# A change to a kernel

A Trainium2 kernel in Tile. Each change is traced through the code before it is run; then its result is given, and at the end why.

## The inputs

From the reference program:

~~~python
D_MODEL = 2048
BATCH = 1
SEQ = 512
DEPTH = 1
DEC_BATCH = 8
DEC_SEQ = 4
PAST_LEN = 2048
PAGE_SIZE = 128
ATTN_WIDTH = D_MODEL // 2
HEAD_DIM = 64
N_HEADS = ATTN_WIDTH // HEAD_DIM
DILATED_PATTERNS = ((128, 1), (512, 4), (2048, 16))
MAX_WINDOW = max(w for w, _ in DILATED_PATTERNS)
POOL_WIDTH = D_MODEL - ATTN_WIDTH
POOL_WINDOWS = (2, 4, 8, 16)
N_POOL_GROUPS = len(POOL_WINDOWS)
POOL_GROUP_WIDTH = POOL_WIDTH // N_POOL_GROUPS
POOL_HIST = max(POOL_WINDOWS) - 1
MIX_WIDTH = ATTN_WIDTH + POOL_WIDTH
IN_WIDTH = 4 * ATTN_WIDTH + 2 * POOL_WIDTH
BLOCK = 128
EPS = 1e-6
ATTN_SCALE = HEAD_DIM ** -0.5
kernel_name = "hymba_dilated_window_pool_hybrid_step"
_drawn_inputs = setup_inputs
def setup_inputs(seed: int = 0) -> dict:
    key = jax.random.key(seed)
    ks = jax.random.split(key, 12)
    buf = min(MAX_WINDOW, PAST_LEN)
    f32 = jnp.float32
    x_prompt = jax.random.normal(ks[0], (BATCH, SEQ, D_MODEL), f32)
    x_sample = jax.random.normal(ks[1], (DEC_BATCH, DEC_SEQ, D_MODEL), f32)
    cache_k = jax.random.normal(ks[2], (DEPTH, DEC_BATCH, buf, N_HEADS, HEAD_DIM), f32)
    cache_v = jax.random.normal(ks[3], (DEPTH, DEC_BATCH, buf, N_HEADS, HEAD_DIM), f32)
    state_pool = jax.random.normal(ks[4], (DEPTH, DEC_BATCH, POOL_HIST, POOL_WIDTH), f32)
    norm_g = 1.0 + 0.02 * jax.random.normal(ks[5], (DEPTH, D_MODEL), f32)
    w_in = jax.random.normal(ks[6], (DEPTH, D_MODEL, IN_WIDTH), f32) * D_MODEL ** -0.5
    w_pool = jax.random.normal(ks[7], (DEPTH, N_POOL_GROUPS, POOL_GROUP_WIDTH, POOL_GROUP_WIDTH), f32) * POOL_GROUP_WIDTH ** -0.5
    pool_scale = 1.0 + 0.02 * jax.random.normal(ks[8], (DEPTH, POOL_WIDTH), f32)
    w_out = jax.random.normal(ks[9], (DEPTH, MIX_WIDTH, D_MODEL), f32) * MIX_WIDTH ** -0.5
    final_norm_g = 1.0 + 0.02 * jax.random.normal(ks[10], (D_MODEL,), f32)
    return {"x_prompt": x_prompt, "x_sample": x_sample, "cache_k": cache_k, "cache_v": cache_v,
            "state_pool": state_pool, "norm_g": norm_g, "w_in": w_in, "w_pool": w_pool,
            "pool_scale": pool_scale, "w_out": w_out, "final_norm_g": final_norm_g}
def setup_inputs(seed=0):
    import zlib
    import numpy as np
    out = dict(_drawn_inputs(seed))
    spreads = {}
    factors = {'norm_g': 2.737, 'pool_scale': 8.0, 'final_norm_g': 2.863}
    for name, (base, spread) in spreads.items():
        noise = np.random.default_rng([zlib.crc32(name.encode()), seed]).standard_normal(out[name].shape)
        drawn = base * np.exp(spread * noise) if base else spread * noise
        out[name] = __import__('jax').numpy.asarray(drawn.astype(out[name].dtype))
    for name, factor in factors.items():
        out[name] = (out[name] * factor).astype(out[name].dtype)
    return out
~~~

## The kernel

This version passes the check below. Lines that stand in the diff are not repeated here, as marked.

~~~python
from contextlib import ExitStack
import numpy as np
import concourse.bass as bass
import concourse.tile as tile
from concourse import mybir
from concourse._compat import with_exitstack
F32 = mybir.dt.float32
F32R = mybir.dt.float32r
AF = mybir.ActivationFunctionType
ALU = mybir.AluOpType
AX = mybir.AxisListType
PSUM = bass.MemoryType.PSUM
D = 2048
NP = 512
NB, NS = 8, 4
NT = NP + NB * NS
HALF = NT // 2
DT = D // 128
W = 1024
ROWS = 2048
EPS = 1e-6
# ... lines 22 to 27 stand in the diff
C_OH = 964
C_RC = 996
# ... lines 30 to 40 stand in the diff
    late = ExitStack()
    ctx.enter_context(late)
# ... lines 43 to 66 stand in the diff
    gcol = c[:, C_G:C_G + DT]
    order = []
    for p in range(8):
        order += [("q", p), ("k", p), ("v", p), ("g", p)]
    for g in range(4):
        order += [("u", 2 * g), ("u", 2 * g + 1), ("p", 2 * g), ("p", 2 * g + 1)]
    base = {"q": 0, "k": 8, "v": 16, "g": 24, "u": 32, "p": 40}
    gpe = 2048 // GS
    src = []
    for kind, i in order:
        src += [w_in[base[kind] + i, :, a * GS:(a + 1) * GS] for a in range(gpe)]
    n_in = len(src)
# ... lines 79 to 88 stand in the diff
            wL[n] = wp.tile([128, GS], F32R, name="wL", bufs=2)
            act.activation(wH[n], raw[n], AF.Copy)
            dve.tensor_tensor(wL[n], raw[n], wH[n].bitcast(F32), ALU.subtract)
    w_load(0)
    xH = [per.tile([128, NT], F32R, name=f"xH{d}") for d in range(DT)]
    xL = [per.tile([128, NT], F32R, name=f"xL{d}") for d in range(DT)]
    acc = at.tile([128, NT], F32, name="acc", tag="sil", bufs=2)
    rstd = per.tile([128, NT], F32, name="rstd")
    xr = {}
    def x_load(d):
        xr[d] = at.tile([128, NT], F32, name="xr", tag="PT", bufs=3)
        sp.dma_start(xr[d], xT[:, d, :])
    def x_split(d):
        act.activation(xH[d], xr[d], AF.Copy, scale=gcol[:, d:d + 1])
        dve.scalar_tensor_tensor(xL[d], xr[d], gcol[:, d:d + 1], xH[d].bitcast(F32), ALU.mult, ALU.subtract)
# ... lines 104 to 110 stand in the diff
    pool.memset(ones, 1.0)
    exph = per.tile([128, 1], F32, name="exph")
    pool.memset(exph, -0.5)
    zero = per.tile([128, 1], F32, name="zero")
    pool.memset(zero, 0.0)
    def pow_rstd(dst, s, n):
        pool.tensor_scalar(dst, s, 1.0 / D, EPS, op0=ALU.mult, op1=ALU.add)
        pool.tensor_tensor(dst, dst, exph[:n].to_broadcast(list(dst.shape)), ALU.pow)
    def rstd_rows():
        b = bank()
        for t in range(5):
            n = 128 if t < 4 else 32
            pe.matmul(b[:n, t:t + 1], acc[:, 128 * t:128 * t + n], ones, start=True, stop=True)
        r5 = per.tile([128, 5], F32, name="r5")
        dve.memset(r5, 1.0)
        dve.tensor_copy(r5[:, 0:4], b[:, 0:4])
        dve.tensor_copy(r5[:32, 4:5], b[:32, 4:5])
        pow_rstd(r5, r5, 128)
        b2 = bank()
        for t in range(4):
            pe.transpose(b2[:, 128 * t:128 * t + 128], r5[:, t:t + 1].to_broadcast([128, 128]), ident)
        dve.tensor_copy(rstd[:, 0:512], b2)
        b3 = bank()
# ... lines 134 to 140 stand in the diff
    PA = per.tile([128, 412], F32, name="PA")
    pool.memset(PA, 0.0)
    pr = {}
# ... lines 144 to 155 stand in the diff
    def scaled(ps, neg=None, tag="zr", bufs=2):
        z = slot(tag, bufs)
        for h in range(2):
            s = slice(h * HALF, (h + 1) * HALF)
            if neg is None:
                dve.tensor_tensor(z[:, s], ps[h], rstd[:, s], ALU.mult)
            else:
                dve.scalar_tensor_tensor(z[:, s], ps[h], neg, rstd[:, s], ALU.mult, ALU.mult)
        return z
    def sample_rows(z):
        b = bank()
        pe.transpose(b[0:32, 0:128], z[:, NP:NT], ident)
# ... lines 168 to 192 stand in the diff
            o, n = 64 * s, 64 - 64 * s
# ... lines 194 to 252 stand in the diff
                S = bank()
# ... lines 254 to 306 stand in the diff
        else:
            sp.dma_start(t[0:96], cache[b, 1536:1920, cols].rearrange("(a r) e -> a r e", r=4))
            t2 = sa.tile([128, 256], F32, name="kvc", bufs=2)
            sp.dma_start(t2, cache[b, 1920:2048, cols])
            kvt[n] = (t, t2)
    def kv_store(n):
        Q, kv, b, h = halves[n]
        out = (ks, vs)[kv]
        cols = slice(256 * Q, 256 * Q + 256)
        t = kvt[n]
        if h == 0:
            sp.dma_start(out[b, 0:1520, cols].rearrange("(a r) e -> a r e", r=16)[:, 12:16, :], t[0][1:96])
# ... lines 319 to 432 stand in the diff
        hist[cb] = at.tile([128, NB, 15], F32, name="hist", bufs=2)
        sp.dma_start(hist[cb].rearrange("p b t -> p (b t)"), stT[:, 120 * cb:120 * cb + 120])
    def ev_u(cb, ps):
        g = cb // 2
        w = 2 << g
        U = slot("qS", 2)
# ... lines 439 to 464 stand in the diff
                                 US[:, :, 15:19], ALU.mult, ALU.subtract)
# ... lines 466 to 488 stand in the diff
            pH, pL = pg[g][k]
            ws = slice(256 * k + 128 * d, 256 * k + 128 * d + 128)
            for n, (a, b) in enumerate(((h, pH), (h, pL), (l, pH))):
# ... lines 492 to 504 stand in the diff
    evac = {"q": ev_q, "k": ev_k, "v": ev_v, "g": ev_g, "u": ev_u, "p": ev_p}
    bulk = []
    for b in range(NB):
        for a in range(6):
            for s_, d_ in ((ck, ks), (cv, vs)):
                lo = 256 * a
# ... lines 511 to 516 stand in the diff
                sp.dma_start(*bulk[bulk_n[0]])
                bulk_n[0] += 1
    mixH, mixL = {}, {}
    def mix_split(e, k):
        m = mixA[e] if e < 8 else mixP[e - 8]
        mixH[e] = per.tile([128, NT], F32R, name=f"xH{k}")
# ... lines 523 to 529 stand in the diff
    w_split(0)
    last = len(order) - 1
    spg = 16 // gpe
    for eb, (kind, i) in enumerate(order):
        ps = [pm.tile([128, 512], F32, name="mm")[:, :HALF] for _ in range(2)]
        for d in range(DT):
            n, r = divmod(eb * DT + d, spg)
            if eb == 0:
                if d + 2 < DT:
                    x_load(d + 2)
                x_split(d)
            if r == 0:
                w_load(n + 2)
                w_split(n + 1)
            ws = slice(128 * r, 128 * r + 128)
            for m, (a, b) in enumerate(((wH[n], xH[d]), (wH[n], xL[d]), (wL[n], xH[d]))):
                for h in range(2):
                    pe.matmul(ps[h], a[:, ws], b[:, h * HALF:(h + 1) * HALF], start=(d == 0 and m == 0),
                              stop=(d == DT - 1 and m == 2))
            if eb == 0 and d == DT - 1:
                kv_advance(0)
# ... lines 551 to 586 stand in the diff
                    pe.matmul(acc5[t], a[:, 128 * t:128 * t + 128], b[:, ws], start=(e == 0 and m == 0),
                              stop=(e == 15 and m == 2))
            if e % 4 == 3:
                for j in range(4):
                    n2, r2 = divmod(n_in * epg + cc * 16 + e - 3 + j, epg)
                    pe.matmul(acc5[4][32 * j:32 * j + 32], mixS[:, e - 3 + j],
                              raw[n2][:, 512 * r2:512 * r2 + 512], start=(e == 3), stop=(e == 15),
                              skip_group_check=True, tile_position=(0, 32 * j))
        for t in range(4):
            dve.tensor_tensor(xt[t][:, cols], acc5[t], xt[t][:, cols], ALU.add)
# ... lines 597 to 612 stand in the diff
    out = np.zeros((128, C_N), f)
    out[:, C_ID:C_ID + 128] = np.eye(128, dtype=f)
    def nbias(delta):
        n = (delta <= 128).astype(int) + ((delta % 4 == 0) & (delta <= 512)) + ((delta % 16 == 0) & (delta <= 2048))
        n = np.where(delta >= 0, n, 0)
        return np.where(n > 0, -np.log(np.maximum(n, 1)), MASKED).astype(f)
    p = np.arange(128)[:, None]
    out[:, C_NBP:C_NBP + NP] = nbias(384 + p - np.arange(NP)[None, :])
    i = (p // 4) % 4
    row = np.arange(96)[None, :]
    j = np.arange(4)[None, :]
    out[:, C_NBS:C_NBS + 96] = nbias(ROWS + i - (16 * row + i))
    out[:, C_NBS + 96:C_NBS + 192] = nbias(ROWS + i - (1536 + 4 * row + i))
    out[:, C_NBS + 192:C_NBS + 196] = nbias(i - j)
    out[:, C_NBS + 196:C_NBS + 324] = nbias(ROWS + i - (1920 + np.arange(128)[None, :]))
    out[:64, C_OH:C_OH + 32] = (np.arange(64)[:, None] % 32 == np.arange(32)[None, :])
    for g in range(4):
        out[:, C_RC + 16 * g:C_RC + 16 * g + 16] = 1.0 / np.arange(1, 17, dtype=f)
    return out
_OUTS = [("y", (NT, D)), ("kpT", (W, NP)), ("vpT", (W, NP)), ("ppT", (128, 120)), ("ks", (NB, ROWS, W)),
         ("vs", (NB, ROWS, W)), ("psT", (128, 960))]
def kernel(**inputs):
    import concourse.bacc as _bacc
    import concourse.tile as _tile
    from concourse import mybir as _mybir
    from concourse.bass_utils import run_bass_kernel_spmd as _run
    a = {k: np.asarray(v) for k, v in inputs.items()}
    x = np.concatenate([a["x_prompt"].reshape(NP, D), a["x_sample"].reshape(NB * NS, D)])
    cst = _constants()
    cst[:, C_G:C_G + DT] = a["norm_g"].reshape(DT, 128).T
    cst[:, C_PS:C_PS + 8] = a["pool_scale"].reshape(8, 128).T
    ins = {
        "xT": x.T.reshape(DT, 128, NT).transpose(1, 0, 2),
        "xtok": x,
        "ck": a["cache_k"].reshape(NB, ROWS, W),
        "cv": a["cache_v"].reshape(NB, ROWS, W),
        "stT": a["state_pool"].reshape(NB, 15, 8, 128).transpose(3, 2, 0, 1).reshape(128, 960),
        "w_in": a["w_in"].reshape(DT, 128, 48, 128).transpose(2, 1, 0, 3).reshape(48, 128, 2048),
        "w_pool": a["w_pool"].reshape(4, 2, 128, 256).transpose(2, 0, 1, 3).reshape(128, 2048),
        "w_out": a["w_out"].reshape(16, 128, 4, 512).transpose(2, 1, 0, 3).reshape(4, 128, 8192),
        "cst": cst,
        "fg": a["final_norm_g"].reshape(D),
    }
    nc = _bacc.Bacc("TRN2", target_bir_lowering=False, num_devices=1)
    arrays, args = {}, []
    for name, v in ins.items():
        v = np.ascontiguousarray(v)
        arrays[f"in_{name}_dram"] = v
        args.append(nc.dram_tensor(f"in_{name}_dram", v.shape, _mybir.dt.from_np(v.dtype), kind="ExternalInput").ap())
    for name, shape in _OUTS:
        args.append(nc.dram_tensor(f"out_{name}_dram", shape, _mybir.dt.float32, kind="ExternalOutput").ap())
    with _tile.TileContext(nc) as tc:
        kernel_body(tc, *args)
    r = _run(nc, [arrays], core_ids=[0])
    o = {name: r.results[0][f"out_{name}_dram"] for name, _ in _OUTS}
    return (
        o["y"][:NP].reshape(1, NP, D),
        o["y"][NP:].reshape(NB, NS, D),
        np.ascontiguousarray(o["kpT"].T).reshape(1, 1, NP, 16, 64),
        np.ascontiguousarray(o["vpT"].T).reshape(1, 1, NP, 16, 64),
        np.ascontiguousarray(o["ppT"].reshape(128, 8, 15).transpose(2, 1, 0)).reshape(1, 1, 15, W),
        o["ks"].reshape(1, NB, ROWS, 16, 64),
        o["vs"].reshape(1, NB, ROWS, 16, 64),
        np.ascontiguousarray(o["psT"].reshape(128, 8, NB, 15).transpose(2, 3, 1, 0)).reshape(1, NB, 15, W),
    )
~~~

## The check

Each version is built for the chip and then run in the instruction-level simulator with its race detector on. The run must end, and the outputs must be finite and agree with the reference within bounds. A version can fail by a data race, a semaphore race, a deadlock, NaN or inf, wrong values, a read of memory that it has not written, or a refusal by the build. The simulator fills memory that was never written with NaN and refuses most reads of bytes that still belong to an earlier tile. Tile gives a tile its slot at its first write; tiles of one tag take their slots in the order in which the code first writes them, while other ready work may be reordered; a deadlock over slots is found when the kernel is built.

## Change 1, to the kernel above

~~~diff
--- before.py
+++ after.py
@@ -22,6 +22,8 @@
 BIG = 3.0e38
 MASKED = 1.0e30
 GS = 1024
+KV_BUFS = 4
+KV_LAG = 5.0
 C_ID = 0
 C_NBP = 128
 C_NBS = 640
@@ -30,11 +32,43 @@
 C_G = 1060
 C_PS = 1076
 C_N = 1084
+class Paced:
+    def __init__(self, eng, now, cost):
+        self.eng, self.now, self.cost, self.t = eng, now, cost, 0.0
+    def __getattr__(self, name):
+        f = getattr(self.eng, name)
+        def call(*args, **kw):
+            self.t = max(self.t, self.now()) + self.cost(name, args, kw)
+            return f(*args, **kw)
+        return call
+def _free(ap):
+    n = 1
+    for d in ap.shape[1:]:
+        n *= d
+    return n
+def _pe_cost(name, args, kw):
+    n = _free(args[0])
+    if name == "transpose":
+        return 0.11
+    if args[1].dtype == F32R:
+        return max(n, 256) / 2400
+    t = 4 * max(n, 64) / 2400
+    return t / 4 if kw.get("tile_position") is not None else t / (2 if args[1].shape[-1] == 64 else 1)
+def _dve_cost(name, args, kw):
+    n = _free(args[1] if name == "tensor_reduce" else args[0])
+    fast = name in ("tensor_scalar", "tensor_copy") and args[1].space != PSUM
+    return 0.07 + n / (1920 if fast else 960)
+def _act_cost(name, args, kw):
+    return 0.06 if name == "dma_start" else 0.2 + _free(args[0]) / 1200
 @with_exitstack
 def kernel_body(ctx: ExitStack, tc: tile.TileContext, xT, xtok, ck, cv, stT, w_in, w_pool, w_out,
                            cst, fg, y, kpT, vpT, ppT, ks, vs, psT):
     nc = tc.nc
-    pe, act, dve, pool, sp = nc.tensor, nc.scalar, nc.vector, nc.gpsimd, nc.sync
+    sp = nc.sync
+    pe = Paced(nc.tensor, lambda: 0.0, _pe_cost)
+    act = Paced(nc.scalar, lambda: pe.t, _act_cost)
+    dve = Paced(nc.vector, lambda: pe.t, _dve_cost)
+    pool = Paced(nc.gpsimd, lambda: pe.t, lambda name, args, kw: 0.1 + _free(args[0]) / 430)
     ctx.enter_context(tc.manual_schedule())
     per = ctx.enter_context(tc.tile_pool(name="per", bufs=1))
     wp = ctx.enter_context(tc.tile_pool(name="wp", bufs=1))
@@ -43,24 +77,40 @@
     at = late.enter_context(tc.tile_pool(name="at", bufs=1))
     sa = late.enter_context(tc.tile_pool(name="sa", bufs=1))
     pm = late.enter_context(tc.tile_pool(name="pm", bufs=4, space=PSUM))
-    px = late.enter_context(tc.tile_pool(name="px", bufs=3, space=PSUM))
+    px = late.enter_context(tc.tile_pool(name="px", bufs=2, space=PSUM))
     po = late.enter_context(tc.tile_pool(name="po", bufs=1, space=PSUM))
     def bank(shape=(128, 512)):
-        return px.tile(list(shape), F32, name="aux", bufs=3)
+        return px.tile(list(shape), F32, name="aux", bufs=2)
     def slot(tag, bufs, dt=F32, cols=NT):
         return at.tile([128, cols], dt, name=tag, tag=tag, bufs=bufs)
-    tasks = []
-    clock = [0]
-    def spawn(gen, delay=0):
-        tasks.append([clock[0] + delay, gen])
+    tasks, fillers = [], []
+    def spawn(gen, delay=0.0):
+        tasks.append([pe.t + delay, gen])
+    def resume(t):
+        try:
+            w = next(t[1])
+        except StopIteration:
+            return False
+        t[0] = w if callable(w) else pe.t + (w or 0.0)
+        return True
+    def due(t):
+        return t[0]() if callable(t[0]) else t[0] <= pe.t
     def tick():
-        clock[0] += 1
         for t in list(tasks):
-            if t[0] <= clock[0]:
-                try:
-                    t[0] = clock[0] + (next(t[1]) or 1)
-                except StopIteration:
-                    tasks.remove(t)
+            if due(t) and not resume(t):
+                tasks.remove(t)
+        for t in list(fillers):
+            n = 0
+            while n < 4 and due(t):
+                n += 1
+                if not resume(t):
+                    fillers.remove(t)
+                    break
+    def after(*engines):
+        t = max(e.t for e in engines) + 0.25
+        return lambda: pe.t >= t
+    def idle(e, slack=0.2):
+        return lambda: e.t <= pe.t + slack
     c = per.tile([128, C_N], F32, name="cst")
     sp.dma_start(c, cst)
     ident = c[:, C_ID:C_ID + 128]
@@ -79,10 +129,14 @@
     for cc in range(4):
         src += [w_out[cc, :, a * GS:(a + 1) * GS] for a in range(8192 // GS)]
     raw, wH, wL = {}, {}, {}
+    fin = []
     def w_load(n):
         if n < len(src) and n not in raw:
-            raw[n] = wp.tile([128, GS], F32, name="raw", bufs=3)
-            act.dma_start(raw[n], src[n])
+            if n < n_in + 2:
+                raw[n] = wp.tile([128, GS], F32, name="raw", bufs=3)
+            else:
+                raw[n] = fin[0].tile([128, GS], F32, name="raw2", bufs=4)
+            (act if n < n_in else sp).dma_start(raw[n], src[n])
     def w_split(n):
         if n < len(src) and n not in wH:
             wH[n] = wp.tile([128, GS], F32R, name="wH", bufs=2)
@@ -104,7 +158,7 @@
         if d == 0:
             pool.tensor_tensor(acc, xr[d], xr[d], ALU.mult)
         else:
-            sq = at.tile([128, NT], F32, name="sq", tag="P", bufs=2)
+            sq = at.tile([128, NT], F32, name="sq", tag="sc", bufs=2)
             pool.tensor_tensor(sq, xr[d], xr[d], ALU.mult)
             pool.tensor_tensor(acc, acc, sq, ALU.add)
     ones = per.tile([128, 1], F32, name="ones")
@@ -134,7 +188,13 @@
         pe.transpose(b3[:, 0:32], r5[:32, 4:5].to_broadcast([32, 128]), ident[:32, :32])
         dve.tensor_copy(rstd[:, 512:544], b3[:, 0:32])
     mixA = [per.tile([128, NP], F32, name=f"mixA{i}") for i in range(8)]
-    mixP = [per.tile([128, NP], F32, name=f"mixP{i}") for i in range(8)]
+    mixP = {}
+    spare = {"P": (2, 3, 4, 5), "tmp": (6, 7)}
+    used = {"P": 0, "tmp": 0}
+    def lent(name):
+        k = spare[name][used[name] % len(spare[name])]
+        used[name] += 1
+        return per.tile([128, NP], F32, name=name, tag=f"mixP{k}")
     mixS = per.tile([128, 16, 32], F32, name="mixS")
     oh = per.tile([64, 32], F32R, name="oh")
     dve.tensor_copy(oh, c[0:64, C_OH:C_OH + 32])
@@ -144,12 +204,12 @@
     qd = {}
     def quad(Q):
         if Q not in qd:
-            r = sa.tile([64, 256], F32, name="kvnew", bufs=2)
+            r = sa.tile([64, 256], F32, name="kvnew", bufs=3)
             qd[Q] = dict(
                 q=sa.tile([64, 256], F32R, name="qm", bufs=2),
                 k=r[0:32],
                 v=r[32:64],
-                sil=sa.tile([128, 2, 32], F32, name="silS", bufs=2),
+                sil=sa.tile([128, 2, 32], F32, name="silS", bufs=3),
                 ready=set(),
             )
         return qd[Q]
@@ -168,25 +228,35 @@
         return b[0:32, 0:128]
     def ev_q(p, ps):
         z = scaled(ps, -0.125)
+        yield after(dve)
+        yield lambda: scored[0] >= p - 1
+        Q, a = divmod(p, 2)
+        b = sample_rows(z)
         st = []
         for s in range(2):
             o, n = 64 * s, 64 - 64 * s
             t = slot("qS", 2, F32R)
             act.activation(t[o:o + 64, :NP], z[o:o + 64, :NP], AF.Copy)
-            dve.tensor_tensor(t[n:n + 64, :NP], z[o:o + 64, :NP], t[o:o + 64, :NP].bitcast(F32), ALU.subtract)
             st.append(t)
+        yield after(act, pe)
+        for s in range(2):
+            o, n = 64 * s, 64 - 64 * s
+            dve.tensor_tensor(st[s][n:n + 64, :NP], z[o:o + 64, :NP], st[s][o:o + 64, :NP].bitcast(F32),
+                              ALU.subtract)
         pr[p] = dict(qS=st)
-        yield 1
-        Q, a = divmod(p, 2)
-        b = sample_rows(z)
-        yield 1
         qm = quad(Q)["q"]
         cols = slice(128 * a, 128 * a + 128)
         act.activation(qm[0:32, cols], b, AF.Copy)
         dve.tensor_tensor(qm[32:64, cols], b, qm[0:32, cols].bitcast(F32), ALU.subtract)
+        if a == 1:
+            yield after(dve)
+            quad(Q)["ready"].add("q")
     def ev_k(p, ps):
         z = scaled(ps)
+        yield after(dve)
         sp.dma_start(kpT[128 * p:128 * p + 128, :], z[:, :NP])
+        Q, a = divmod(p, 2)
+        b = sample_rows(z)
         st = []
         kL = slot("kL", 1, F32R)
         for s in range(2):
@@ -194,59 +264,66 @@
             t = slot("kHH", 2, F32R)
             act.activation(t[o:o + 64, :NP], z[o:o + 64, :NP], AF.Copy)
             dve.tensor_copy(t[n:n + 64, :NP], z[o:o + 64, :NP])
-            dve.tensor_tensor(kL[o:o + 64, :NP], z[o:o + 64, :NP], t[o:o + 64, :NP].bitcast(F32), ALU.subtract)
             st.append(t)
+        dve.tensor_copy(quad(Q)["k"][:, 128 * a:128 * a + 128], b)
+        yield after(act)
+        for s in range(2):
+            o, n = 64 * s, 64 - 64 * s
+            dve.tensor_tensor(kL[o:o + 64, :NP], z[o:o + 64, :NP], st[s][o:o + 64, :NP].bitcast(F32), ALU.subtract)
         pr[p].update(kHH=st, kL=kL)
-        yield 1
-        Q, a = divmod(p, 2)
-        b = sample_rows(z)
-        yield 1
-        dve.tensor_copy(quad(Q)["k"][:, 128 * a:128 * a + 128], b)
+        spawn(prompt_scores(p), 1.0)
+        spawn(prompt_values(p), 2.0)
         if a == 1:
+            yield after(dve)
+            quad(Q)["ready"].add("k")
+            kv_new()
             for bb in range(NB):
                 sp.dma_start(ks[bb, 2044:2048, 256 * Q:256 * Q + 256], quad(Q)["k"][4 * bb:4 * bb + 4])
-            quad(Q)["ready"].add("k")
     def ev_v(p, ps):
         z = scaled(ps)
+        yield after(dve)
         sp.dma_start(vpT[128 * p:128 * p + 128, :], z[:, :NP])
-        yield 1
+        yield lambda: valued[0] >= p - 1
         b = bank()
         for j in range(4):
             pe.transpose(b[:, 128 * j:128 * j + 128], z[:, 128 * j:128 * j + 128], ident)
         Q, a = divmod(p, 2)
         b2 = sample_rows(z)
-        yield 1
+        yield after(pe)
         vt = slot("vt", 1)
         act.activation(vt[:, :NP], b, AF.Copy)
         dve.tensor_copy(quad(Q)["v"][:, 128 * a:128 * a + 128], b2)
         pr[p]["vt"] = vt
+        yield after(act, dve)
         if a == 1:
+            quad(Q)["ready"].add("v")
+            kv_new()
             for bb in range(NB):
                 sp.dma_start(vs[bb, 2044:2048, 256 * Q:256 * Q + 256], quad(Q)["v"][4 * bb:4 * bb + 4])
-            quad(Q)["ready"].add("v")
-        spawn(prompt_pair(p), 1)
     def silu(ps):
-        z = scaled(ps, tag="sil", bufs=2)
+        z = scaled(ps, 0.5, tag="sil", bufs=2)
+        yield after(dve)
         e = slot("e", 1)
-        act.activation(e, z, AF.Exp, scale=-1.0)
-        yield 1
-        dve.tensor_scalar(e, e, 1.0, None, op0=ALU.add)
-        dve.reciprocal(e, e)
-        dve.tensor_tensor(z, z, e, ALU.mult)
+        act.activation(e, z, AF.Tanh)
+        yield after(act)
+        dve.scalar_tensor_tensor(z, e, 1.0, z, ALU.add, ALU.mult)
         return z
     def ev_g(p, ps):
         z = yield from silu(ps)
+        yield after(dve)
         Q, a = divmod(p, 2)
         act.activation(quad(Q)["sil"][:, a], z[:, NP:NT], AF.Copy)
         if a == 1:
             quad(Q)["ready"].add("g")
         pr[p]["sil"] = z
-    def prompt_pair(p):
+    scored = [-1]
+    def prompt_scores(p):
         st = pr[p]
-        O = po.tile([128, NP], F32, name="O")
+        st["P"] = {}
         for i in range(4):
             nk = 128 * (i + 1)
             qs = slice(128 * i, 128 * i + 128)
+            yield lambda: len(st["P"]) < 2
             Ss = []
             for s in range(2):
                 o = 64 * s
@@ -254,53 +331,77 @@
                 pe.matmul(S[:, :nk], st["qS"][s][:, qs], st["kHH"][s][:, :nk], start=True, stop=False)
                 pe.matmul(S[:, :nk], st["qS"][s][o:o + 64, qs], st["kL"][o:o + 64, :nk], start=False, stop=True)
                 Ss.append(S)
-            yield 1
+            if i == 3:
+                scored[0] = p
+            yield after(pe)
             Ps, ns = [], []
             for s in range(2):
-                P = slot("P", 2)
-                n = at.tile([128, 4], F32, name="n", bufs=4)
+                P = lent("P")
+                n = at.tile([128, 4], F32, name="n", bufs=6)
                 dve.tensor_tensor_reduce(P[:, :nk], Ss[s][:, :nk], c[:, C_NBP + NP - nk:C_NBP + NP], 1.0, BIG,
                                          ALU.add, ALU.min, n[:, 0:1])
-                act.activation(P[:, :nk], P[:, :nk], AF.Exp, bias=n[:, 0:1], scale=-1.0, accum_out=n[:, 1:2])
                 Ps.append(P)
                 ns.append(n)
-            yield 1
+                yield after(dve)
+                act.activation(P[:, :nk], P[:, :nk], AF.Exp, bias=n[:, 0:1], scale=-1.0, accum_out=n[:, 1:2])
             for s in range(2):
+                if s == 1:
+                    yield after(act)
                 dve.reciprocal(ns[s][:, 2:3], ns[s][:, 1:2])
                 dve.tensor_scalar(Ps[s][:, :nk], Ps[s][:, :nk], ns[s][:, 2:3], None, op0=ALU.mult)
-            yield 2
+            yield after(dve)
+            st["P"][i] = Ps
+    def prompt_values(p):
+        st = pr[p]
+        for i in range(4):
+            nk = 128 * (i + 1)
+            qs = slice(128 * i, 128 * i + 128)
+            yield lambda: i in st["P"]
+            Ps = st["P"][i]
             Ts = []
             for s in range(2):
                 T = bank()
                 for j in range(i + 1):
                     pe.transpose(T[:, 128 * j:128 * j + 128], Ps[s][:, 128 * j:128 * j + 128], ident)
                 Ts.append(T)
-            yield 1
+            del st["P"][i]
+            yield after(pe)
             PTs = [slot("PT", 3) for s in range(2)]
             act.activation(PTs[0][:, :nk], Ts[0][:, :nk], AF.Copy)
-            dve.tensor_copy(PTs[1][:, :nk], Ts[1][:, :nk])
-            yield 2
+            act.activation(PTs[1][:, :nk], Ts[1][:, :nk], AF.Copy)
+            yield after(act)
+            yield lambda: "vt" in st
+            if i == 0:
+                O = po.tile([128, NP], F32, name="O")
             for j in range(i + 1):
                 for s in range(2):
                     pe.matmul(O[64 * s:64 * s + 64, qs], st["vt"][:, 128 * j + 64 * s:128 * j + 64 * s + 64],
                               PTs[s][:, 128 * j:128 * j + 128], start=(j == 0), stop=(j == i),
                               skip_group_check=True)
-        while "sil" not in st:
-            yield 1
-        yield 1
+        yield lambda: "sil" in st
+        yield after(pe)
         dve.tensor_tensor(mixA[p], O, st["sil"][:, :NP], ALU.mult)
-        del pr[p]
-    halves = [(Q, kv, b, h) for Q in range(4) for kv in range(2) for b in range(NB) for h in range(2)]
+        valued[0] = p
+    valued = [-1]
+    units = [(0, 0, b) for b in range(NB)]
+    for Q in range(3):
+        units.append((Q + 1, 0, 0))
+        for b in range(NB):
+            units.append((Q, 1, b))
+            if b + 1 < NB:
+                units.append((Q + 1, 0, b + 1))
+    units += [(3, 1, b) for b in range(NB)]
+    halves = [u + (h,) for u in units for h in range(2)]
     at_half = {k: n for n, k in enumerate(halves)}
     kvt = {}
-    kv_state = [0, 0]
+    kv_state = [0, 0, 0]
+    kv_time = {}
     def kv_load(n):
-        if n >= len(halves):
-            return
         Q, kv, b, h = halves[n]
         cache = (ck, cv)[kv]
         cols = slice(256 * Q, 256 * Q + 256)
-        t = sa.tile([128, NS, 256], F32, name="kv", bufs=4)
+        t = sa.tile([128, NS, 256], F32, name="kv", bufs=KV_BUFS)
+        kv_time[n] = pe.t
         if h == 0:
             sp.dma_start(t[0:96], cache[b, 0:1536, cols].rearrange("(a r) e -> a r e", r=16)[:, 0:4, :])
             kvt[n] = (t,)
@@ -319,114 +420,139 @@
         else:
             sp.dma_start(out[b, 1532:1916, cols].rearrange("(a r) e -> a r e", r=4), t[0][0:96])
             sp.dma_start(out[b, 1916:2044, cols], t[1])
-    AHEAD = 3
+    def kv_new():
+        while kv_state[2] < kv_state[0]:
+            Q, kv, b, h = halves[kv_state[2]]
+            if Q not in qd or "kv"[kv] not in qd[Q]["ready"]:
+                break
+            if h == 1:
+                r = qd[Q]["kv"[kv]]
+                sp.dma_start(kvt[kv_state[2]][0][96:100], r[4 * b:4 * b + 4, None, :].to_broadcast([4, NS, 256]))
+            kv_state[2] += 1
     def kv_advance(n):
-        while kv_state[0] < min(n + AHEAD + 1, len(halves)):
+        while kv_state[0] < min(n + KV_BUFS, len(halves)):
             kv_load(kv_state[0])
             kv_state[0] += 1
-        while kv_state[1] < min(n + AHEAD, kv_state[0]):
+            kv_new()
+        while kv_state[1] < min(n + KV_BUFS - 1, kv_state[0]):
             kv_store(kv_state[1])
             kv_state[1] += 1
-    def new_rows(n, kv, Q, b):
-        r = quad(Q)["kv"[kv]]
-        sp.dma_start(kvt[n][0][96:100], r[4 * b:4 * b + 4, None, :].to_broadcast([4, NS, 256]))
+    def ready(Q, what):
+        return lambda: Q in qd and what in qd[Q]["ready"]
+    QBs, SCs, sampled, qb_n = {}, {}, set(), [0, 0]
+    def sample_queries():
+        for Q in range(4):
+            yield ready(Q, "q")
+            for b in range(NB):
+                for i in (0, 2):
+                    yield lambda: qb_n[0] - qb_n[1] < 2
+                    qb_n[0] += 1
+                    B = bank((128, 2, 256))
+                    for i2 in range(2):
+                        r = 4 * b + i + i2
+                        pe.matmul(B[:, i2], oh[:, r:r + 1].to_broadcast([64, 128]), qd[Q]["q"], start=True, stop=True)
+                    yield after(pe)
+                    QB = sa.tile([128, 2, 256], F32, name="QB", bufs=2)
+                    act.activation(QB, B, AF.Copy)
+                    yield after(act)
+                    QBs[Q, b, i] = QB
     def sample_all():
-        for Q in range(4):
-            yield from sample_quad(Q)
-    def until(Q, what):
-        while Q not in qd or what not in qd[Q]["ready"]:
-            yield 1
-    def sample_quad(Q):
-        yield from until(Q, "k")
-        q = quad(Q)
-        SC = sa.tile([128, 3, 128], F32, name="SC", bufs=1)
-        for b in range(NB):
-            QB = sa.tile([128, NS, 256], F32, name="QB", bufs=1)
-            for h in range(2):
-                B = bank((128, 2, 256))
-                for i2 in range(2):
-                    r = 4 * b + 2 * h + i2
-                    pe.matmul(B[:, i2], oh[:, r:r + 1].to_broadcast([64, 128]), q["q"], start=True, stop=True)
-                yield 1
-                act.activation(QB[:, 2 * h:2 * h + 2], B, AF.Copy)
-            for h in range(2):
-                n = at_half[Q, 0, b, h]
-                kv_advance(n)
-                if h == 1:
-                    new_rows(n, 0, Q, b)
-                yield 1
-                t = kvt.pop(n)
-                for part in range(len(t)):
-                    nr = 128 if part else (96, 100)[h]
-                    seg = h + part
-                    for i in (0, 2):
-                        tmp = sa.tile([128, 2, 256], F32, name="tmp", tag="tmp", bufs=1)
-                        kt = t[part][:nr, None, :].to_broadcast([nr, 2, 256]) if part else t[0][:nr, i:i + 2]
-                        dve.tensor_tensor(tmp[:nr], kt, QB[:nr, i:i + 2], ALU.mult)
+        pieces = []
+        def reduce_last():
+            if pieces:
+                dve.tensor_reduce(*pieces.pop(0), AX.X, ALU.add)
+        for Q, kv, b in units:
+            n = at_half[Q, kv, b, 0]
+            kv_advance(n)
+            if kv == 0:
+                yield ready(Q, "k")
+                if b == 0:
+                    SCs[Q] = sa.tile([128, 3, 128], F32, name="SC", bufs=1)
+                yield lambda: pe.t > kv_time[n + 1] + KV_LAG
+                (tA,), (tB, tC) = kvt.pop(n), kvt.pop(n + 1)
+                for i in (0, 2):
+                    yield lambda: (Q, b, i) in QBs
+                    QB = QBs.pop((Q, b, i))
+                    for seg, nr, t in ((0, 96, tA), (1, 100, tB), (2, 128, tC)):
+                        yield idle(pool)
+                        tmp = lent("tmp").rearrange("p (i e) -> p i e", i=2)
+                        kt = t[:nr, None, :].to_broadcast([nr, 2, 256]) if seg == 2 else t[:nr, i:i + 2]
+                        pool.tensor_tensor(tmp[:nr], kt, QB[:nr], ALU.mult)
+                        reduce_last()
                         lo = 16 * b + 4 * i
-                        dve.tensor_reduce(SC[:nr, seg, lo:lo + 8],
-                                          tmp[:nr].rearrange("p i (h d) -> p (i h) d", d=64), AX.X, ALU.add)
-                        yield 1
-        yield from until(Q, "v")
-        yield from until(Q, "g")
-        n0 = at_half[Q, 1, 0, 0]
-        kv_advance(n0 - 1)
-        T = bank()
-        lo = 0
-        for seg, nr in enumerate((96, 100, 128)):
-            pe.transpose(T[:, lo:lo + nr], SC[:nr, seg], ident[:nr, :nr])
-            lo += nr
-        yield 1
-        sb = sa.tile([128, 324], F32, name="sb", bufs=1)
-        n = at.tile([128, 4], F32, name="n", bufs=4)
-        dve.tensor_tensor_reduce(sb, T[:, :324], c[:, C_NBS:C_NBS + 324], 1.0, BIG, ALU.add, ALU.min, n[:, 0:1])
-        act.activation(sb, sb, AF.Exp, bias=n[:, 0:1], scale=-1.0, accum_out=n[:, 1:2])
-        yield 1
-        dve.reciprocal(n[:, 2:3], n[:, 1:2])
-        dve.tensor_scalar(sb, sb, n[:, 2:3], None, op0=ALU.mult)
-        yield 1
-        T = bank()
-        lo = 0
-        for seg, nr in enumerate((96, 100, 128)):
-            pe.transpose(T[:nr, 128 * seg:128 * seg + 128], sb[:, lo:lo + nr], ident)
-            lo += nr
-        yield 1
-        dve.tensor_copy(PA[:96, 0:128], T[:96, 0:128])
-        dve.tensor_copy(PA[:100, 128:256], T[:100, 128:256])
-        act.activation(PA[:, 256:384], T[:, 256:384], AF.Copy)
-        yield 1
-        for b2 in range(0, NB, 2):
-            O = bank((128, 2, 256))
-            for b in (b2, b2 + 1):
-                nA, nB = at_half[Q, 1, b, 0], at_half[Q, 1, b, 1]
-                kv_advance(nA)
-                kv_advance(nB)
-                new_rows(nB, 1, Q, b)
-                yield 3
-                tA, (tB, tC) = kvt.pop(nA)[0], kvt.pop(nB)
-                Ob = O[:, b - b2]
+                        pieces.append((SCs[Q][:nr, seg, lo:lo + 8], tmp[:nr].rearrange("p i (h d) -> p (i h) d", d=64)))
+                    qb_n[1] += 1
+                if b == NB - 1:
+                    yield after(pool)
+                    reduce_last()
+                    spawn(sample_softmax(Q))
+                    yield lambda: Q in softened
+            else:
+                yield lambda: Q in sampled
+                yield ready(Q, "v")
+                yield ready(Q, "g")
+                yield lambda: pe.t > kv_time[n + 1] + KV_LAG
+                (tA,), (tB, tC) = kvt.pop(n), kvt.pop(n + 1)
+                if b % 2 == 0:
+                    O = po.tile([128, 2, 256], F32, name="OS", bufs=1)
+                Ob = O[:, b % 2]
                 for seg, t, nr, m in ((2, tC, 128, 32), (0, tA, 96, 4), (1, tB, 100, 4)):
                     for i in range(NS):
                         lo = 128 * seg + 16 * b + 4 * i
                         pe.matmul(Ob[32 * i:32 * i + m], PA[:nr, lo:lo + m], t if seg == 2 else t[:nr, i],
                                   start=(seg == 2), stop=(seg == 1), skip_group_check=True,
                                   tile_position=(0, 32 * i))
-                yield 3
-            ov = sa.tile([128, 512], F32, name="ov", tag="tmp", bufs=1)
-            act.activation(ov, O.rearrange("p a b -> p (a b)"), AF.Copy)
-            yield 1
-            T = bank()
-            for m in range(4):
-                pe.transpose(T[:, 128 * m:128 * m + 128], ov[:, 128 * m:128 * m + 128], ident)
-            yield 1
-            for s in range(2):
-                lo = 64 * s
-                o4 = mixS[lo:lo + 64, 2 * Q:2 * Q + 2, 4 * b2:4 * b2 + 8]
-                for bb in range(2):
-                    Tb = T[lo:lo + 64, 256 * bb + s:256 * bb + 256]
-                    Tap = bass.AP(tensor=Tb.tensor, offset=Tb.offset, ap=[Tb.ap[0], [130, 2], [32, 4]])
-                    dve.tensor_tensor(o4[:, :, 4 * bb:4 * bb + 4], Tap,
-                                      q["sil"][lo:lo + 64, :, 4 * (b2 + bb):4 * (b2 + bb) + 4], ALU.mult)
+                if b % 2 == 1:
+                    spawn(sample_out(Q, b - 1, O))
+        reduce_last()
+    softened = set()
+    def sample_softmax(Q):
+        SC = SCs.pop(Q)
+        yield after(dve)
+        T = bank()
+        lo = 0
+        for seg, nr in enumerate((96, 100, 128)):
+            pe.transpose(T[:, lo:lo + nr], SC[:nr, seg], ident[:nr, :nr])
+            lo += nr
+        softened.add(Q)
+        yield after(pe)
+        sb = sa.tile([128, 324], F32, name="sb", bufs=1)
+        n = at.tile([128, 4], F32, name="n", bufs=6)
+        dve.tensor_tensor_reduce(sb, T[:, :324], c[:, C_NBS:C_NBS + 324], 1.0, BIG, ALU.add, ALU.min, n[:, 0:1])
+        yield after(dve)
+        act.activation(sb, sb, AF.Exp, bias=n[:, 0:1], scale=-1.0, accum_out=n[:, 1:2])
+        yield after(act)
+        dve.reciprocal(n[:, 2:3], n[:, 1:2])
+        dve.tensor_scalar(sb, sb, n[:, 2:3], None, op0=ALU.mult)
+        yield after(dve)
+        T = bank()
+        lo = 0
+        for seg, nr in enumerate((96, 100, 128)):
+            pe.transpose(T[:nr, 128 * seg:128 * seg + 128], sb[:, lo:lo + nr], ident)
+            lo += nr
+        yield after(pe)
+        act.activation(PA[:96, 0:128], T[:96, 0:128], AF.Copy)
+        act.activation(PA[:100, 128:256], T[:100, 128:256], AF.Copy)
+        act.activation(PA[:, 256:384], T[:, 256:384], AF.Copy)
+        yield after(act)
+        sampled.add(Q)
+    def sample_out(Q, b2, O):
+        yield after(pe)
+        ov = sa.tile([128, 512], F32, name="ov", bufs=1)
+        act.activation(ov, O.rearrange("p a b -> p (a b)"), AF.Copy)
+        yield after(act)
+        T = bank()
+        for m in range(4):
+            pe.transpose(T[:, 128 * m:128 * m + 128], ov[:, 128 * m:128 * m + 128], ident)
+        yield after(pe)
+        for s in range(2):
+            lo = 64 * s
+            o4 = mixS[lo:lo + 64, 2 * Q:2 * Q + 2, 4 * b2:4 * b2 + 8]
+            for bb in range(2):
+                Tb = T[lo:lo + 64, 256 * bb + s:256 * bb + 256]
+                Tap = bass.AP(tensor=Tb.tensor, offset=Tb.offset, ap=[Tb.ap[0], [130, 2], [32, 4]])
+                dve.tensor_tensor(o4[:, :, 4 * bb:4 * bb + 4], Tap,
+                                  qd[Q]["sil"][lo:lo + 64, :, 4 * (b2 + bb):4 * (b2 + bb) + 4], ALU.mult)
     pg = {}
     hist = {}
     def hist_load(cb):
@@ -439,26 +565,28 @@
         US = sa.tile([128, NB, 19], F32, name="US", bufs=1)
         dve.memset(U[:, 0:15], 0.0)
         hist_load(cb)
-        act.activation(US[:, :, 0:15], hist[cb], AF.Copy)
         dve.tensor_tensor(U[:, 15:15 + HALF], ps[0], rstd[:, 0:HALF], ALU.mult)
         dve.tensor_tensor(U[:, 15 + HALF:15 + NP], ps[1][:, :NP - HALF], rstd[:, HALF:NP], ALU.mult)
         dve.tensor_tensor(US[:, :, 15:19], ps[1][:, NP - HALF:HALF].rearrange("p (b t) -> p b t", b=NB),
                           rstd[:, NP:NT].rearrange("p (b t) -> p b t", b=NB), ALU.mult)
-        yield 1
+        yield 3.0
+        act.activation(US[:, :, 0:15], hist[cb], AF.Copy)
         sp.dma_start(ppT[:, 15 * cb:15 * cb + 15], U[:, NP:NP + 15])
         st = at.tile([128, NB, 15], F32, name="hist", bufs=2)
         act.activation(st, US[:, :, 4:19], AF.Copy)
         sp.dma_start(psT[:, 120 * cb:120 * cb + 120], st.rearrange("p b t -> p (b t)"))
+        yield after(act)
         a, aS = U, US
         for k in range(g + 1):
             sh = 1 << k
-            b = slot("P", 2)
+            b = slot("sc", 2)
             bS = sa.tile([128, NB, 19], F32, name="bS", bufs=2)
             lo = 2 * sh - 1
+            yield idle(dve)
             dve.tensor_tensor(b[:, lo:527], a[:, lo:527], a[:, lo - sh:527 - sh], ALU.add)
             dve.tensor_tensor(bS[:, :, lo:19], aS[:, :, lo:19], aS[:, :, lo - sh:19 - sh], ALU.add)
             a, aS = b, bS
-            yield 1
+        yield idle(dve)
         z = slot("kL", 1)
         dve.scalar_tensor_tensor(z[:, :NP], a[:, 15:527], 1.0 / w, U[:, 15:527], ALU.mult, ALU.subtract)
         dve.scalar_tensor_tensor(z[:, NP:NT].rearrange("p (b t) -> p b t", b=NB), aS[:, :, 15:19], 1.0 / w,
@@ -466,23 +594,26 @@
         f = at.tile([128, 16], F32, name="fix", bufs=1)
         dve.tensor_tensor(f[:, :w - 1], a[:, 15:15 + w - 1], c[:, C_RC + 16 * g:C_RC + 16 * g + w - 1], ALU.mult)
         dve.tensor_tensor(z[:, :w - 1], f[:, :w - 1], U[:, 15:15 + w - 1], ALU.subtract)
-        yield 1
+        if cb % 2 == 0:
+            r = slot("vt", 1)
+            sp.dma_start(r[:, :512], w_pool[:, 512 * g:512 * g + 512])
+        yield after(dve)
         pH, pL = slot("PT", 3, F32R), slot("zr", 2, F32R)
         act.activation(pH, z, AF.Copy)
+        yield after(act)
         dve.tensor_tensor(pL, z, pH.bitcast(F32), ALU.subtract)
         pg.setdefault(g, []).append((pH, pL))
         if cb % 2 == 0:
-            r = slot("vt", 1)
-            sp.dma_start(r[:, :512], w_pool[:, 512 * g:512 * g + 512])
-            yield 4
+            yield 4.0
             h, l = slot("kHH", 2, F32R), slot("kHH", 2, F32R)
             act.activation(h[:, :512], r[:, :512], AF.Copy)
+            yield after(act)
             dve.tensor_tensor(l[:, :512], r[:, :512], h[:, :512].bitcast(F32), ALU.subtract)
             pg[g, "w"] = (h, l)
     def pool_out(cb, sil):
         g, d = divmod(cb, 2)
-        while len(pg.get(g, [])) < 2 or (g, "w") not in pg:
-            yield 1
+        yield lambda: len(pg.get(g, [])) == 2 and (g, "w") in pg
+        yield after(dve)
         h, l = pg[g, "w"]
         ps = [pm.tile([128, 512], F32, name="mm")[:, :HALF] for _ in range(2)]
         for k in range(2):
@@ -492,13 +623,12 @@
                 for hf in range(2):
                     pe.matmul(ps[hf], a[:, ws], b[:, hf * HALF:(hf + 1) * HALF], start=(k == 0 and n == 0),
                               stop=(k == 1 and n == 2))
-        yield 1
+        yield after(pe)
         sc = c[:, C_PS + cb:C_PS + cb + 1]
+        mixP[cb] = per.tile([128, NP], F32, name=f"mixP{cb}", tag=f"mixP{cb}")
         dve.scalar_tensor_tensor(mixP[cb][:, :HALF], ps[0], sc, sil[:, :HALF], ALU.mult, ALU.mult)
         dve.scalar_tensor_tensor(mixP[cb][:, HALF:NP], ps[1][:, :NP - HALF], sc, sil[:, HALF:NP], ALU.mult, ALU.mult)
         dve.scalar_tensor_tensor(mixS[:, 8 + cb], ps[1][:, NP - HALF:], sc, sil[:, NP:NT], ALU.mult, ALU.mult)
-        done.add(cb)
-    done = set()
     def ev_p(cb, ps):
         z = yield from silu(ps)
         yield from pool_out(cb, z)
@@ -511,6 +641,7 @@
                 bulk.append((d_[b, lo:lo + 256].rearrange("(a r) e -> a (r e)", r=16)[:, 0:12 * W],
                              s_[b, lo:lo + 256].rearrange("(a r) e -> a (r e)", r=16)[:, 4 * W:16 * W]))
     bulk_n = [0]
+    bulk_t = [0.0]
     def bulk_some(n=1):
         for _ in range(n):
             if bulk_n[0] < len(bulk):
@@ -523,7 +654,8 @@
         mixL[e] = per.tile([128, NT], F32R, name=f"xL{k}")
         act.activation(mixH[e][:, :NP], m, AF.Copy)
         dve.tensor_tensor(mixL[e][:, :NP], m, mixH[e][:, :NP].bitcast(F32), ALU.subtract)
-    spawn(sample_all())
+    fillers.append([0.0, sample_queries()])
+    fillers.append([0.0, sample_all()])
     x_load(0)
     w_load(1)
     x_load(1)
@@ -551,36 +683,41 @@
             if eb == 1 and d == 4:
                 rstd_rows()
             tick()
-            step = eb * DT + d
-            if (32 <= step < 100 and step % 4 == 0) or (step > 600 and step % 4 == 0):
+            if (22 < pe.t < 70 or not fillers) and pe.t > bulk_t[0]:
                 bulk_some()
+                bulk_t[0] = pe.t + 2.6
             if eb == last and 2 <= d < 10:
                 mix_split(d - 2, d - 2)
-        spawn(evac[kind](i, ps), 1 if eb else 6)
-    while tasks:
+        spawn(evac[kind](i, ps), 0.4 if eb else 5.0)
+    print("end of projections", pe.t, dve.t, act.t, len(tasks), len(fillers), kv_state, len(halves))
+    while tasks or fillers:
+        pe.t += 0.2
         tick()
     late.close()
-    fin = ctx.enter_context(tc.tile_pool(name="fin", bufs=1))
+    fo = ctx.enter_context(tc.tile_pool(name="fin", bufs=1))
+    fin.append(fo)
     pf = ctx.enter_context(tc.tile_pool(name="pf", bufs=8, space=PSUM))
-    fgb = fin.tile([128, D], F32, name="fgb")
-    xt = [fin.tile([128, D], F32, name=f"xt{t}") for t in range(5)]
+    w_load(n_in + 2)
+    fgb = fo.tile([128, D], F32, name="fgb")
+    xt = [fo.tile([128, D], F32, name=f"xt{t}") for t in range(5)]
+    rows = [128, 128, 128, 128, 32]
     for t in range(5):
-        nr = 128 if t < 4 else 32
-        sp.dma_start(xt[t][:nr], xtok[128 * t:128 * t + nr])
+        sp.dma_start(xt[t][:rows[t]], xtok[128 * t:128 * t + rows[t]])
     sp.dma_start(fgb, bass.AP(tensor=fg.tensor, offset=fg.offset, ap=[[0, 128], [1, D]]))
-    ss = fin.tile([128, 5, 4], F32, name="ss")
+    ss = fo.tile([128, 5, 4], F32, name="ss")
     epg = GS // 512
+    left = len(bulk) - bulk_n[0]
     for cc in range(4):
         acc5 = [pf.tile([128, 512], F32, name="acc5") for _ in range(5)]
         cols = slice(512 * cc, 512 * cc + 512)
         for e in range(16):
             n, r = divmod(n_in * epg + cc * 16 + e, epg)
             if r == 0:
-                w_load(n + 2)
+                w_load(n + 3)
                 w_split(n + 1)
             if cc == 0 and 8 + e < 16:
                 mix_split(8 + e, 8 + e)
-            bulk_some()
+            bulk_some(1 + (cc * 16 + e < left - 56))
             ws = slice(512 * r, 512 * r + 512)
             for t in range(4):
                 for m, (a, b) in enumerate(((mixH[e], wH[n]), (mixH[e], wL[n]), (mixL[e], wH[n]))):
@@ -597,16 +734,20 @@
         for j in range(4):
             dve.tensor_tensor(xt[4][:32, cols], acc5[4][32 * j:32 * j + 32], xt[4][:32, cols], ALU.add)
         for t in range(5):
-            nr = 128 if t < 4 else 32
-            junk = fin.tile([128, 512], F32, name="junk", bufs=1)
+            nr = rows[t]
+            junk = fo.tile([128, 512], F32, name="junk", bufs=2)
             act.activation(junk[:nr], xt[t][:nr, cols], AF.Square, accum_out=ss[:nr, t, cc:cc + 1])
+            dve.tensor_tensor(xt[t][:nr, cols], xt[t][:nr, cols], fgb[:nr, cols], ALU.mult)
     bulk_some(len(bulk))
     for t in range(5):
-        nr = 128 if t < 4 else 32
-        r = fin.tile([128, 2], F32, name="rf", bufs=2)
+        nr = rows[t]
+        r = fo.tile([128, 2], F32, name="rf", bufs=5)
         dve.tensor_reduce(r[:nr, 0:1], ss[:nr, t], AX.X, ALU.add)
         pow_rstd(r[:nr, 1:2], r[:nr, 0:1], nr)
-        dve.scalar_tensor_tensor(xt[t][:nr], xt[t][:nr], r[:nr, 1:2], fgb[:nr], ALU.mult, ALU.mult)
+        if t % 2:
+            act.activation(xt[t][:nr], xt[t][:nr], AF.Copy, scale=r[:nr, 1:2])
+        else:
+            dve.tensor_scalar(xt[t][:nr], xt[t][:nr], r[:nr, 1:2], None, op0=ALU.mult)
         sp.dma_start(y[128 * t:128 * t + nr], xt[t][:nr])
 def _constants():
     f = np.float32
~~~

### Trace

1. The diff, in order.
 - Adds `KV_BUFS`, `KV_LAG` and a `Paced` wrapper that keeps a modelled time per engine while the code is traced.
 - PSUM: `px` goes from 3 to 2 banks, and `po` gains a second tag, `OS`.
 - Tasks are paced by modelled time, and a `fillers` list is added.
 - Late weights go to `raw2` in the final pool; `sq` and the pool sums move from `P` to `sc`.
 - `lent` puts `P` on tags `mixP2..5` and `tmp` on `mixP6,7`; `mixP` becomes a late dict.
 - `kvnew` and `silS` get 3 buffers, `QB` gets 2 half-size ones, `n` gets 6.
 - The evacuations are regrouped, silu uses Tanh, and the prompt pair splits into scores and values.
 - Sample attention becomes units, with products on `pool`. The final stage is reordered.

2. PSUM. `pm` 4 + `px` 2 + `O` 1 + `OS` 1 = 8 banks, and `acc5` opens after `late.close()`. Full but legal.

3. SBUF is tight, so bytes per partition, padded to 32.
 - `per`: xH and xL 32×2176 = 69632, rstd 2176, mixA 16384, mixP tags 16384, mixS 2048, oh 128, PA 1664, cst 4352, small 128, total 112896.
 - `wp`: 7×4096 = 28672.
 - `at`: 16 slots of 2176 (sil 2, PT 3, sc 2, zr 2, qS 2, kL 1, kHH 2, vt 1, e 1) = 34816, plus n 192, hist 960, fix 64, total 36032.
 - `sa`: kvnew 3072, qm 2048, silS 768, kv 16384, kvc 2048, SC 1536, QB 4096, sb 1312, ov 2048, US 608, bS 1216, total 35136.
 - Sum 212736. The Trainium skill's SBUF page gives about 208 KiB usable, so about 100 bytes remain.
 - Final stage: 141568 + fgb 8192 + xt 40960 + raw2 16384 + junk 4096 + ss 96 + rf 160 = 211456. It fits.

4. Arithmetic of silu. `z = scaled(ps, 0.5, ...)` is x/2; `AF.Tanh`, then `(e + 1.0) * z` gives x/2·(1+tanh(x/2)) = x·sigmoid(x). Equal. `scalar_tensor_tensor` with one PSUM tensor input is legal.

5. Is `rstd` written before the first `ev_q`? Block 0 takes 96 matmuls of 272/2400, 10.9. `ev_q(0)` is due near 15.9. `rstd_rows()` is emitted at block 1, d = 4, near 14.3, before that tick. Closed by the delay `5.0`.

6. Slots of lent `P`. Four slots, two per `i`. `yield lambda: len(st["P"]) < 2` admits one finished pair plus one in progress. Across p the dict is new, so could scores(p+1) find four live? Four blocks are about 43 modelled units, and values(p) drains once `vt` exists, nearly three blocks before k(p+1) ends. `mixP[2..5]` is first written in `p` blocks, well after pair 7 drains.

7. Lent `tmp` against `mixP[6]`. `reduce_last()` leaves one pending product, and the next lent tile takes the other slot. `mixP[6]` comes near block 46. The last K units start after k7, block 30. A K unit costs 6×1.29 = 7.7 on `pool`, after a lag of up to 5; eight K/V pairs take about 105, roughly eight blocks. They end before block 46.

8. `kv` slots. At unit n, `kv_advance(n)` loads n+2 and n+3 into the slots of n-2 and n-1. The earlier unit's products or matmuls are already emitted, and its stores too, since stores reach n+KV_BUFS-2. `kv_new` writes rows 96:100 either at load or when `ready` is set, in unit order; the consumer waits for `ready`. `t[:100]` is therefore written before the read.

9. Three `kvnew` and two `qm`. Quad Q+3 writes `kvnew` in `ev_k` at block 8Q+25; V of Q ends about 105 after block 8Q+13, and twelve blocks are over 130. `qm` of Q+2 is written at block 8Q+16, eleven blocks after k(2Q+1); the queries of Q end about 105 after it. Both leave room.

10. `PA` is one tile, yet `sample_softmax(Q+1)` is spawned before unit (Q,1,7). Can it overwrite `PA` before that unit reads it? `softened.add` comes right after the first transposes. The filler then needs four resumes and emits its matmuls a tick later: its halves were loaded at the entry of (Q+1,0,7), more than `KV_LAG` before. The softmax still has five separate resumes (reduce, Exp, reciprocal, transposes, copies), at most one per tick. The reads are emitted first and Tile orders the overwrite behind them.

11. `SC` has one buffer. Its next writer follows `yield lambda: Q in softened`, set once the transposes are emitted. Columns 16b+4i..+8 for i = 0, 2 cover all 128.

12. `OS` and `ov`, one buffer each. In the tail, (3,1,0) and (3,1,1) can go together; b = 2 was loaded at the entry of b = 1 and waits 5 more. The copy in `sample_out` is due about 0.25 after the matmuls. The pairs stay apart. In `OS`, the second batch's start clears the bits of the bank's quadrants; the first batch is complete by then and its data stays, as the Trainium skill's PSUM page states.

13. Two `aux` banks shared by many tasks. A third bank's matmul stalls PE until one of the two held banks is read. A cycle can come from a copy of the later bank ahead of the held banks' readers on one in-order engine.
 - Scores are read by `dve`; `Ts`, `QB`, `PA` and `ov` are read by `act`. A delayed `Ss[1]` reduce does not sit behind a `Ts` copy.
 - `ev_q` is weaker: its bank is read after `yield after(act, pe)`, about 1.5 later, so a `Ts` copy of a third bank could be emitted ahead. That needs values(p-1) to be transposing in that window. `lambda: scored[0] >= p - 1` stops scores, not values. values(p-1) gets past its `"vt" in st` wait when v(p-1) is evacuated, two blocks earlier (about 22), with three rounds left of about 5 each. It likely ends first, but the margin rests on timing not counted exactly here.

14. Final stage. `raw2` has 4 buffers and at n loads n+3 into n-1. At e = 2 that slot is still to be read by the e = 3 sample matmuls; the DMA waits on PE, and PE needs only chunks already loaded. xt times `fgb` follows Square, then the scale by r: the same product as before.

15. The mm banks, `zr`, `PT` and `vt` in the pool phase: u0 u1 p0 p1 u2 leaves each `pL` read by `pool_out` before its slot returns, and `vt` is reused after pair 7.

16. Weighing. No wrong value or unwritten read was found. The closest points are about 100 bytes of SBUF and the `aux` banks around `ev_q`, where a build deadlock is the only plausible failure. The riskiest new access is the overwrite of `PA`, closed by `softened.add(Q)` standing ahead of the remaining softmax stages. A pass is forecast.

Verdict before the run: it passes the check (chance of passing: 66 in 100).

### Result

The version passed the check.

## Why change 1 passed

A near version deadlocked:

~~~text
DeadlockException: Deadlock detected!
Tile kvnew_3562 (needed by I-3731, InstTensorCopy from kernel.py::42) is waiting for a slot of tag 'kvnew' (without tag= or offset=, a tile's tag is its name) of pool 'sa' (bufs=2); all of that tag's slots are held by kvnew_1927, kvnew_495.
Tile tmp_3747 (needed by I-3748, InstTensorTensor from kernel.py::42) is waiting for a slot of tag 'mixP6' of pool 'per' (bufs=1); all of that tag's slots are held by tmp_3702.
Tile QB_3767 (needed by I-3768, InstActivation from kernel.py::42) is waiting for a slot of tag 'QB' (without tag= or offset=, a tile's tag is its name) of pool 'sa' (bufs=2); all of that tag's slots are held by QB_3576, QB_3664.
[cut]
~~~

From that version to this one:

~~~diff
--- before.py
+++ after.py
@@ -205,10 +205,10 @@
     def quad(Q):
         if Q not in qd:
-            r = sa.tile([64, 256], F32, name="kvnew", bufs=2)
+            r = sa.tile([64, 256], F32, name="kvnew", bufs=3)
             qd[Q] = dict(
                 q=sa.tile([64, 256], F32R, name="qm", bufs=2),
                 k=r[0:32],
                 v=r[32:64],
-                sil=sa.tile([128, 2, 32], F32, name="silS", bufs=2),
+                sil=sa.tile([128, 2, 32], F32, name="silS", bufs=3),
                 ready=set(),
             )
~~~

The place most likely to break was the life of a quad's `kvnew` tile. In the new order the K units of quad Q+1 alternate with the V units of quad Q, so the sample filler still has rows of Q's tile to use while `ev_k` of a later quad first writes its own.

With `bufs=2` the near version deadlocked: the third `kvnew` tile, needed by a `tensor_copy`, found both slots held by two earlier ones. That copy is likely `dve.tensor_copy(quad(Q)["k"][:, 128 * a:128 * a + 128], b)` for Q = 2, with quads 0 and 1 holding the slots. `tc.manual_schedule()` keeps `dve` in the order written, so the reductions behind that copy cannot run. Likely for that reason `tmp_3702` keeps `mixP6`, the next product waits, and both `QB` slots stay held.

The line that keeps it right is `r = sa.tile([64, 256], F32, name="kvnew", bufs=3)`: quad 2 takes a free slot, and only quad 3 must wait for quad 0. `silS` also went to 3, but the printed part of the message names no `silS`; whether it alone would block is not run. The rule, that a tile waits for a slot of its tag until a holder is released, comes from the message.

On a chip. No chip run of this version is shown, and a pass in the simulator leaves that open.

The trace in hindsight. Step 9 decided it: it set three `kvnew` against the time at which Q+3 first writes and found V of Q ended. It did not say that two would deadlock.

Step 3 stands on recount. `ones`, `exph`, `zero` and `r5` are four tiles, 4 + 4 + 4 + 20 bytes, each padded to 32, so "small 128" holds; `oh` is [64, 32] F32R, 128; the sums hold and about 100 bytes remain.

Two steps are false in a detail. Step 7 calls 105 "roughly eight blocks"; at 10.9 a block it is nearly ten, which still ends near block 40, before block 46. Step 13 says that the banks of `ov` are read by `act`: `act` reads `OS` to make `ov`, but the `aux` bank that `ov` is transposed into is read by `dve.tensor_tensor`, and the first bank of `sample_softmax` is read by `dve` too. Steps 6, 7, 9 and 13 rest on modelled times, an estimate; step 13 left its margin uncounted. The pass settles the build deadlocks over `aux`, `qm` and space for this schedule.

To carry over. When a change interleaves the consumers of two groups, count for each per-group tag how many groups are still unread when the next group's first write is issued on an in-order engine, and compare that with `bufs`.
